# Deferring the evacuation of the early up-projection block pairs and the first operand step of the last token tile around the switch from `k4` to the `wr`/`sp_`/`u2` pools

A Trainium2 kernel in Tile, reviewed for correctness before it was run.

## The reference

~~~python
import jax, jax.numpy as jnp
from jax import lax
import numpy as np
D_MODEL = 1024
BATCH = 1
SEQ = 1024
DEPTH = 1
MIX_WIDTH = D_MODEL
POOL_WIDTH = MIX_WIDTH // 2
POOL_WINDOWS = (2, 4, 8, 16)
N_POOL_GROUPS = len(POOL_WINDOWS)
POOL_GROUP = POOL_WIDTH // N_POOL_GROUPS
NA_WIDTH = MIX_WIDTH - POOL_WIDTH
NA_HEAD_DIM = 64
NA_HEADS = NA_WIDTH // NA_HEAD_DIM
GRID_W = 64
WIN_ROWS = 8
WIN_COLS = 16
COL_BLOCK = 16
COL_BAND = 2 * WIN_COLS
N_COL_BLOCKS = GRID_W // COL_BLOCK
D_FF = 4 * D_MODEL
IN_WIDTH = POOL_WIDTH + 3 * NA_WIDTH
EPS = 1e-6
kernel_name = "hybrid_pool_neighbourhood_attn_block"
def rmsnorm(x, g):
    x32 = x.astype(jnp.float32)
    y = x32 * lax.rsqrt(jnp.mean(jnp.square(x32), axis=-1, keepdims=True) + EPS)
    return y.astype(x.dtype) * g
def pool_mixer(u, w_pool, pool_scale):
    B, T, _ = u.shape
    u32 = u.astype(jnp.float32)
    cs = jnp.concatenate([jnp.zeros((B, 1, POOL_WIDTH), jnp.float32),
                          jnp.cumsum(u32, axis=1)], axis=1)
    t = jnp.arange(T)
    outs = []
    for gi, w in enumerate(POOL_WINDOWS):
        sl = slice(gi * POOL_GROUP, (gi + 1) * POOL_GROUP)
        lo = jnp.clip(t - w // 2, 0, T)
        hi = jnp.clip(t - w // 2 + w, 0, T)
        cs_g = cs[:, :, sl]
        win_sum = jnp.take(cs_g, hi, axis=1) - jnp.take(cs_g, lo, axis=1)
        mean = win_sum / (hi - lo).astype(jnp.float32)[None, :, None]
        outs.append(mean - u32[:, :, sl])
    pooled = jnp.stack(outs, axis=2).astype(u.dtype)
    mixed = jnp.einsum('btgc,gcd->btgd', pooled, w_pool)
    return mixed.reshape(B, T, POOL_WIDTH) * pool_scale
def neighbourhood_attention(q, k, v, rpb):
    B, T, H, dh = q.shape
    rows = T // GRID_W
    kr = min(WIN_ROWS, rows)
    scale = dh ** -0.5
    def to_grid(a):
        return a.reshape(B, rows, GRID_W, H, dh).transpose(0, 3, 1, 2, 4)
    q_g, k_g, v_g = to_grid(q), to_grid(k), to_grid(v)
    cols = np.arange(GRID_W)
    c0 = np.clip(cols - WIN_COLS // 2, 0, GRID_W - WIN_COLS)
    band_start = np.clip(np.arange(N_COL_BLOCKS) * COL_BLOCK - WIN_COLS // 2, 0, GRID_W - COL_BAND)
    key_cols = band_start[:, None] + np.arange(COL_BAND)
    q_cols = (np.arange(N_COL_BLOCKS) * COL_BLOCK)[:, None] + np.arange(COL_BLOCK)
    qc0 = c0[q_cols][:, :, None]
    kc = key_cols[:, None, :]
    col_ok = (kc >= qc0) & (kc < qc0 + WIN_COLS)
    dc_idx = np.clip(kc - q_cols[:, :, None] + WIN_COLS - 1, 0, 2 * WIN_COLS - 2)
    bias_c = rpb[:, :, dc_idx]
    col_ok_b = jnp.asarray(col_ok)[:, :, None, :]
    def row_block(r):
        r0 = jnp.clip(r - kr // 2, 0, rows - kr)
        k_rows = lax.dynamic_slice_in_dim(k_g, r0, kr, axis=2)
        v_rows = lax.dynamic_slice_in_dim(v_g, r0, kr, axis=2)
        k_band = jnp.take(k_rows, key_cols, axis=3)
        v_band = jnp.take(v_rows, key_cols, axis=3)
        q_row = lax.dynamic_index_in_dim(q_g, r, axis=2, keepdims=False)
        q_row = q_row.reshape(B, H, N_COL_BLOCKS, COL_BLOCK, dh)
        s = jnp.einsum('bhjqd,bhijkd->bhjqik', q_row, k_band).astype(jnp.float32) * scale
        dr_idx = r0 + jnp.arange(kr) - r + (WIN_ROWS - 1)
        bias = jnp.take(bias_c, dr_idx, axis=1).transpose(0, 2, 3, 1, 4)
        s = s + bias[None].astype(jnp.float32)
        s = jnp.where(col_ok_b, s, -jnp.inf)
        p = jax.nn.softmax(s.reshape(B, H, N_COL_BLOCKS, COL_BLOCK, kr * COL_BAND), axis=-1)
        p = p.reshape(B, H, N_COL_BLOCKS, COL_BLOCK, kr, COL_BAND).astype(v.dtype)
        o = jnp.einsum('bhjqik,bhijkd->bhjqd', p, v_band)
        return o.reshape(B, H, GRID_W, dh)
    out = lax.map(row_block, jnp.arange(rows))
    return out.transpose(1, 0, 3, 2, 4).reshape(B, T, H * dh)
def setup_inputs(seed: int = 0) -> dict:
    key = jax.random.key(seed)
    ks = jax.random.split(key, 12)
    f32 = jnp.float32
    x = jax.random.normal(ks[0], (BATCH, SEQ, D_MODEL), f32)
    norm_mix_g = 1.0 + 0.02 * jax.random.normal(ks[1], (DEPTH, D_MODEL), f32)
    w_in = jax.random.normal(ks[2], (DEPTH, D_MODEL, IN_WIDTH), f32) * D_MODEL ** -0.5
    w_pool = jax.random.normal(ks[3], (DEPTH, N_POOL_GROUPS, POOL_GROUP, POOL_GROUP), f32) * POOL_GROUP ** -0.5
    pool_scale = 1.0 + 0.1 * jax.random.normal(ks[4], (DEPTH, POOL_WIDTH), f32)
    rpb = 0.5 * jax.random.normal(ks[5], (DEPTH, NA_HEADS, 2 * WIN_ROWS - 1, 2 * WIN_COLS - 1), f32)
    w_out = jax.random.normal(ks[6], (DEPTH, MIX_WIDTH, D_MODEL), f32) * MIX_WIDTH ** -0.5
    norm_mlp_g = 1.0 + 0.02 * jax.random.normal(ks[7], (DEPTH, D_MODEL), f32)
    w_up = jax.random.normal(ks[8], (DEPTH, D_MODEL, D_FF), f32) * D_MODEL ** -0.5
    w_down = jax.random.normal(ks[9], (DEPTH, D_FF, D_MODEL), f32) * D_FF ** -0.5
    final_g = 1.0 + 0.02 * jax.random.normal(ks[10], (D_MODEL,), f32)
    return {"x": x, "norm_mix_g": norm_mix_g, "w_in": w_in, "w_pool": w_pool,
            "pool_scale": pool_scale, "rpb": rpb, "w_out": w_out,
            "norm_mlp_g": norm_mlp_g, "w_up": w_up, "w_down": w_down,
            "final_g": final_g}
def reference(x, norm_mix_g, w_in, w_pool, pool_scale, rpb, w_out,
              norm_mlp_g, w_up, w_down, final_g):
    B, T, _ = x.shape
    for l in range(DEPTH):
        h = rmsnorm(x, norm_mix_g[l])
        proj = h @ w_in[l]
        u = proj[..., :POOL_WIDTH]
        q, k, v = jnp.split(proj[..., POOL_WIDTH:], 3, axis=-1)
        q = q.reshape(B, T, NA_HEADS, NA_HEAD_DIM)
        k = k.reshape(B, T, NA_HEADS, NA_HEAD_DIM)
        v = v.reshape(B, T, NA_HEADS, NA_HEAD_DIM)
        a = pool_mixer(u, w_pool[l], pool_scale[l])
        b = neighbourhood_attention(q, k, v, rpb[l])
        x = x + jnp.concatenate([a, b], axis=-1) @ w_out[l]
        h = rmsnorm(x, norm_mlp_g[l])
        x = x + jnp.square(jax.nn.relu(h @ w_up[l])) @ w_down[l]
    return rmsnorm(x, final_g)
_drawn_inputs = setup_inputs
def setup_inputs(seed=0):
    import zlib
    import numpy as np
    out = dict(_drawn_inputs(seed))
    spreads = {}
    factors = {'norm_mix_g': 4.407, 'norm_mlp_g': 3.445, 'final_g': 2.916}
    for name, (base, spread) in spreads.items():
        noise = np.random.default_rng([zlib.crc32(name.encode()), seed]).standard_normal(out[name].shape)
        drawn = base * np.exp(spread * noise) if base else spread * noise
        out[name] = __import__('jax').numpy.asarray(drawn.astype(out[name].dtype))
    for name, factor in factors.items():
        out[name] = (out[name] * factor).astype(out[name].dtype)
    return out
~~~

## The kernel before

This version passed the check below.

Parts that the change does not touch are left out, as marked.

~~~python
from contextlib import ExitStack
import concourse.bass as bass
import concourse.tile as tile
from concourse import mybir
from concourse.masks import make_identity
from concourse._compat import with_exitstack
F32 = mybir.dt.float32
F32R = mybir.dt.float32r
AF = mybir.ActivationFunctionType
ALU = mybir.AluOpType
PSUM = bass.MemoryType.PSUM
DRAM = bass.MemoryType.DRAM
P = 128
T = 1024
D = 1024
DFF = 4096
NC8 = 8
HALF = 512
WINDOWS = (2, 4, 8, 16)
GW = 64
EPS = 1e-6
BIG = 1e30
BANDS = ((0, 24, 0), (8, 32, 1), (24, 32, 1), (40, 24, 2))
WIDTHS = (24, 32, 24)
WOFF = (0, 24, 56)
WSUM = 80
KR = 12
NPAIR = 16
NARROW, WIDE = 13, 3
EARLY = 4
LOADS, CUTS, STAGGERED = 10, 4, 4
@with_exitstack
def block_kernel(ctx, tc, x, norm_mix_g, w_in, w_pool, pool_scale, rpb, w_out,
# ... lines 34 to 43 left out
    pad0 = ctx.enter_context(tc.tile_pool(name="pad0", bufs=1))
    pad0.tile([P, 88], F32, name="padding0")
    const = ctx.enter_context(tc.tile_pool(name="const", bufs=1))
    dram = ctx.enter_context(tc.tile_pool(name="dram", bufs=1, space=DRAM))
    banks = [tc.tile_pool(name="psum", bufs=2, space=PSUM), tc.tile_pool(name="psum2", bufs=8, space=PSUM)]
    firstp = ExitStack()
    psum = [firstp.enter_context(banks[0])]
    small = ctx.enter_context(tc.tile_pool(name="small", bufs=4))
    pad1 = ctx.enter_context(tc.tile_pool(name="pad1", bufs=1))
    pad1.tile([P, 80], F32, name="padding1")
    ka = ctx.enter_context(tc.tile_pool(name="ka", bufs=2, side="right", reuse_waits="tile"))
    k2 = ctx.enter_context(tc.tile_pool(name="k2", bufs=5, side="right"))
    first = ExitStack()
    kb = first.enter_context(tc.tile_pool(name="kb", bufs=2, side="right"))
    k4 = first.enter_context(tc.tile_pool(name="k4", bufs=1, side="right"))
    def bank(tag):
        return psum[0].tile([P, 512], F32, tag=tag, name=f"ps_{tag}")
    def t2(name, dt=F32):
        return k2.tile([P, 512], dt, tag="k2", name=name)
    def t4(name, dt=F32):
        return k4.tile([P, 1024], dt, tag="k4", name=name, bufs=NARROW)
    def t4w(name, n=1040):
        return k4.tile([P, 1152], F32, tag="k4w", name=name, bufs=WIDE)[:, :n]
    def t16(pool, name):
        return pool.tile([P, 4096], F32R, tag="k16", name=name)
    def r32(ap):
        return ap.bitcast(F32)
    ident = const.tile([P, P], F32, name="ident")
    make_identity(nc, ident)
    mhalf = const.tile([P, 1], F32, name="mhalf")
    nc.gpsimd.memset(mhalf, -0.5)
    psc = const.tile([P, 4], F32, name="psc")
    ef = const.tile([P, 4, 16], F32, name="ef")
# ... lines 77 to 84 left out
    def rstd(ssq):
        ms = small.tile([P, 1], F32, tag="ms", name="ms")
# ... lines 87 to 91 left out
        rs = small.tile([P, 1], F32, tag="rs", name="rs")
        nc.gpsimd.tensor_tensor(out=rs, in0=ms, in1=mhalf, op=ALU.pow)
        return rs
    def sumsq(src, scratch):
        ssq = small.tile([P, 1], F32, tag="ssq", name="ssq")
# ... lines 97 to 105 left out
    def transposed(hn, hi, lo, t0, tags):
        for g in range(2):
# ... lines 108 to 111 left out
            split(hi[g][:, :, t0:t0 + P], lo[g][:, :, t0:t0 + P],
                  pt.rearrange("p (k t) -> p k t", k=4))
    def three(ps, wh, wl, ah, al, first, last, more=False):
        nc.tensor.matmul(ps, wh, ah, start=first, stop=False, skip_group_check=more)
        yield
        nc.tensor.matmul(ps, wh, al, start=False, stop=False, skip_group_check=more)
        yield
        nc.tensor.matmul(ps, wl, ah, start=False, stop=last, skip_group_check=more)
        yield
    later = []
    def step(k):
        if later and k % 4 == 0:
            later.pop(0)()
    def flush():
        while later:
            later.pop(0)()
    def run(steps):
        for k, _ in enumerate(steps):
# ... lines 130 to 132 left out
    vd = dram.tile([T, HALF], F32, name="vd")
    ad = dram.tile([T, D], F32, name="ad")
    di = dram.tile([8, 5, 16, KR, WSUM], F32, name="di")
    df = dram.tile([8, 8, 16, 8, WSUM], F32, name="df")
    x2 = dram.tile([T, D], F32, name="x2")
    us = [dram.tile([NPAIR, P, HALF], F32, name=f"us{i}") for i in range(7)]
    def pieces(hi, lo, src, n, eng=None):
        w = src.shape[1] // n
        for k in range(n):
            sl = slice(k * w, (k + 1) * w)
            later.append(lambda sl=sl: split(hi[:, sl], lo[:, sl], src[:, sl], lo_eng=eng))
    def fetch(col):
        raw = t4("wraw").rearrange("p (c n) -> p c n", c=NC8)
# ... lines 146 to 150 left out
    with ExitStack() as pv:
        vp = pv.enter_context(tc.tile_pool(name="vp", bufs=1))
        hp_ = pv.enter_context(tc.tile_pool(name="hn", bufs=2))
        wvh = vp.tile([P, NC8, HALF], F32R, name="wvh")
        wvl = vp.tile([P, NC8, HALF], F32R, name="wvl")
        gb = vp.tile([P, D], F32, name="gb")
        ones = vp.tile([1, P], F32, name="ones")
        grow = vp.tile([1, D], F32, name="grow")
# ... lines 159 to 166 left out
        tb = pv.enter_context(tc.tile_pool(name="tb", bufs=1))
        p0 = tb.tile([8, 15, 72], F32, name="p0")
        strip = tb.tile([P, 15, 32], F32, name="strip")
# ... lines 170 to 188 left out
        def norm_x(tt):
            hn = hp_.tile([P, D], F32, tag="hn", name="hn")
# ... lines 191 to 210 left out
        tf = tb.tile([P, 15, WSUM], F32, name="tf")
        ti = tb.tile([P, 16, WSUM], F32, name="ti")
# ... lines 213 to 242 left out
        for o in order:
            if isinstance(o, str):
                cols += [512 + int(o[1]) * P, 1024 + int(o[1]) * P]
            else:
                cols.append(o * P)
        weights = [fetch(cols.pop(0))]
        def loaded():
            flush()
            w = weights.pop(0)
            if weights:
                pieces(*weights[0], 2, nc.gpsimd)
            if cols:
                weights.append(fetch(cols.pop(0)))
            return w
        hn = norm_x(1)
        for tt in range(NC8):
# ... lines 259 to 265 left out
            if tt == 3:
                weights.append(fetch(cols.pop(0)))
            if tt == 5:
                pieces(*weights[0], 2, nc.gpsimd)
# ... lines 270 to 283 left out
    def pool_group(g, loaded):
# ... lines 285 to 293 left out
        wg = k2.tile([P, 512], F32, tag="k2", name="wr")[:, :P]
        nc.sync.dma_start(out=wg, in_=w_pool[g])
        wgs = k2.tile([P, 512], F32R, tag="k2", name="wgs")
# ... lines 297 to 323 left out
        while 2 * k < w:
            lo, hi = lo + k, hi - k
            chain.append(lambda k=k, lo=lo, hi=hi: double(k, lo, hi))
            k *= 2
        later.extend(chain + [mean, weights_split, lambda: parts(0), lambda: parts(1)])
        def last():
            mixed[g] = t4("mx")
            for th in range(2):
# ... lines 332 to 334 left out
                nc.scalar.activation(out=mixed[g][:, sl], in_=ps, func=AF.Copy, scale=psc[:, g:g + 1])
        return last
    with ExitStack() as pt_:
        bp = pt_.enter_context(tc.tile_pool(name="bp", bufs=1))
        qk = pt_.enter_context(tc.tile_pool(name="qk", bufs=12))
        sp = pt_.enter_context(tc.tile_pool(name="sp", bufs=4))
        bias = {}
        for e in range(2):
            for rb in range(2):
                bt = bp.tile([P, KR, WSUM], F32, name=f"bias{e}{rb}")
# ... lines 345 to 368 left out
        def tq(name):
            return qk.tile([P, T], F32R, tag="qk", name=name)
# ... lines 371 to 413 left out
        def scores(i):
# ... lines 415 to 425 left out
            s = sp.tile([P, 384], F32, tag="s", name="s")
            mn = small.tile([P, 1], F32, tag="mn", name="mn")
# ... lines 428 to 435 left out
        def softmax(i, s, mn):
            n = KR * BANDS[tiles[i][1]][1]
            sm = small.tile([P, 1], F32, tag="sm", name="sm")
            nc.scalar.activation(out=s[:, :n], in_=s[:, :n], func=AF.Exp,
                                 bias=mn, scale=-1.0, accum_out=sm)
            ri = small.tile([P, 1], F32, tag="ri", name="ri")
# ... lines 442 to 444 left out
        def turned(i, s):
# ... lines 446 to 449 left out
            pth = sp.tile([P, 3, 2, P], F32R, tag="pth", name="pth", bufs=2)
# ... lines 451 to 464 left out
        def gathered(i, po):
# ... lines 466 to 470 left out
            o1 = sp.tile([P, 2, P], F32, tag="o1", name="o1", bufs=2)
# ... lines 472 to 500 left out
        def out_pools():
            wos[1] = t16(kb, "woh"), t16(kb, "wol")
            for th in range(2):
                for n, tt in enumerate(((1, 2, 3, 0), (4, 5, 6, 7))[th]):
# ... lines 505 to 517 left out
                    if th == 0:
                        later.append(lambda g=n: ma[1].append(m_split(mixed[g], 1, tq("msp"))))
                    elif tt < 7:
                        later.append(lambda h=tt - 4: m_attn(h, 0, t4("msp", F32R)))
                if th == 0:
                    flush()
        def filler():
            finish = None
            for o in order[1:]:
# ... lines 527 to 537 left out
                if o == "q3":
                    later.extend(lambda g=g: ma[0].append(m_split(mixed[g], 0, t4("msp", F32R))) for g in range(4))
                    for _ in range(32):
                        next(steps)
                        yield
                    flush()
                    wo_half(0)
                finish = yield from steps
            flush()
            yield from out_pools()
        for e in range(2):
            for rb in range(2):
                load_bias(e, e, rb)
        run(project_qk(0, loaded))
        vraw[0, 0] = load_v(0, 0)
        vhls[0, 0] = split_v(vraw[0, 0], 0)
        vraw[0, 1] = load_v(0, 1)
        fill = enumerate(filler())
        state["done"], state["acc"] = 0, acc
        def pump(upto):
            while state["done"] < upto:
                k = next(fill, None)
                if k is None:
                    return
                state["done"] += 1
                step(k[0])
        soft, turn = {}, {}
        for i in range(len(tiles) + 3):
            if i < len(tiles):
                hp, j, e, rb = tiles[i]
                if (j, e, rb) == (0, 0, 0):
                    bs.append(t4("bt"))
                soft[i], mn = scores(i)
            if i - 2 in soft:
                turn[i - 2] = turned(i - 2, soft.pop(i - 2))
            if i < len(tiles):
                softmax(i, soft[i], mn)
                if i % 4 == 1:
                    v = i // 4 + 1
                    if v < 16:
                        vhls[divmod(v, 4)] = split_v(vraw[divmod(v, 4)], v % 4)
                    if v + 1 < 16:
                        vraw[divmod(v + 1, 4)] = load_v(*divmod(v + 1, 4))
            at = 11 * i if i < 46 else 506 + (i - 46) * 8.4
            pump(at + 5)
            po = values(i - 3, turn.pop(i - 3)) if i - 3 in turn else None
            pump(at + 11)
            if po is not None:
                gathered(i - 3, po)
        for _, k in fill:
            step(0)
        flush()
        m_attn(3, 0, t4("msp", F32R))
    hb = ctx.enter_context(tc.tile_pool(name="hb", bufs=5, reuse_waits="tile"))
    def t_op(pool):
        return pool.tile([P, 2, 4, HALF], F32R, tag="h" if pool is hb else "k16", name="hop")
    ops = {i: t_op(hb) for i in (1, 5, 2, 3, 4)}
    ops.update({i: t_op(ka) for i in (6, 7)})
    raw_early, early = {}, {}
    def load_early(b):
        raw = t4("uraw").rearrange("p (c n) -> p c n", c=NC8)
        nc.sync.dma_start(out=raw, in_=w_up[:, 2 * b * P:(2 * b + 1) * P]
                          .rearrange("(c p) n -> p c n", p=P))
        raw_early[b] = raw
    firstp.close()
    psum[0] = ctx.enter_context(banks[1])
    ctx.enter_context(tc.manual_schedule())
    def bank(name):
        return psum[0].tile([P, 512], F32, tag="b", name=f"ps_{name}")
    lows = []
    def low(key, lo, src, hi):
        lows.append((key, lambda: nc.vector.tensor_tensor(out=lo, in0=src, in1=r32(hi), op=ALU.subtract)))
    def due(*keys):
        while any(k in keys for k, _ in lows):
            lows.pop(0)[1]()
    def vec(out, in0, in1, op):
        nc.vector.tensor_tensor(out=out, in0=in0, in1=in1, op=op)
        if lows:
            lows.pop(0)[1]()
    def cut2(key, hi, lo, src):
        nc.scalar.copy(out=hi, in_=src)
        low(key, lo, src, hi)
    def split_early(b):
        raw, out = raw_early[b], []
        for k in range(2):
            s = t4("us", F32R).rearrange("p (l c n) -> p l c n", l=2, c=4)
            cut2(("us", b, k), s[:, 0], s[:, 1], raw[:, 4 * k:4 * k + 4, :])
            out.append(s)
        early[b] = out
    def product(ps, s, t, more=False):
        for c in range(4):
            run(three(ps, s[:, 0, c], s[:, 1, c], t[:, 0, c], t[:, 1, c], c == 0 and not more, c == 3, more))
    def op_split(i, tsl, src):
        cut2(("op", i), ops[i][:, 0, :, tsl], ops[i][:, 1, :, tsl], src)
    halves = {}
    def raws_of(t0):
        if t0 not in halves:
            if t0 == 3:
                bb = [t2("b"), t2("b")]
            else:
                t = t4("both")
                bb = [t[:, :HALF], t[:, HALF:]]
            halves[t0] = [x.rearrange("p (k t) -> p k t", k=4) for x in bb]
        return halves[t0]
    def turn(hn):
        pts = []
        for g in range(2):
            pt = bank("t")
            for k in range(4):
                c = 4 * g + k
                nc.tensor.transpose(pt[:, k * P:(k + 1) * P], hn[:, c * P:(c + 1) * P], ident)
            pts.append(pt.rearrange("p (k t) -> p k t", k=4))
        return pts
    def operands(pts, tt):
        th, t0 = divmod(tt, 4)
        tsl = slice(t0 * P, (t0 + 1) * P)
        b11, b21 = raws_of(t0)
        if th == 0:
            def first_half():
                for i, b, pv in zip((1, 2), (b11, b21), pts):
                    nc.scalar.copy(out=b, in_=pv)
                    op_split(i, tsl, b)
            return [first_half]
        t1, t2_, b22 = [t2("t").rearrange("p (k t) -> p k t", k=4) for _ in range(3)]
        def sub(i, d, x, y):
            vec(d, x, y, ALU.subtract)
            op_split(i, tsl, d)
        def start():
            nc.scalar.copy(out=b22, in_=pts[1])
            sub(5, t1, pts[0], b11)
        def last():
            due(("op", 7))
            sub(4, b21, t2_, b21)
            op_split(3, tsl, b22)
        return [start, lambda: sub(6, t2_, pts[1], t1), lambda: sub(7, b11, t2_, b11), last]
    acc = state["acc"]
    def load_acc(tt):
        if tt < NC8:
            a = acc[tt] = t4w("acc", D)
            nc.sync.dma_start(out=a, in_=ad[tt * P:(tt + 1) * P, :])
    load_acc(1)
    gb2 = t4w("gb2", D)
    nc.sync.dma_start(out=gb2, in_=norm_mlp_g[0].partition_broadcast(P))
    px, pe, pw, pz = {}, {}, {}, {}
    r11, r12, r21, r22 = {}, {}, {}, {}
    hns, rest = {}, []
    def out_tile(tt):
        while rest:
            rest.pop(0)()
        a = acc[tt]
        for nh in range(2):
            nsl = slice(nh * HALF, (nh + 1) * HALF)
            ps = bank("o")
            run(out_half(mb[tt // 4], wos[1], tt, nh, ps))
            vec(a[:, nsl], ps, a[:, nsl], ALU.add)
        nc.sync.dma_start(out=x2[tt * P:(tt + 1) * P, :], in_=a)
        load_acc(tt + 2)
        hns[tt] = t4("hn2")
        rs = rstd([sumsq(a, hns[tt])])
        rest.append(lambda: nc.vector.scalar_tensor_tensor(out=hns[tt], in0=a, scalar=rs, in1=gb2,
                                                           op0=ALU.mult, op1=ALU.mult))
    def m_second(h):
        m = t4("msp", F32R).rearrange("p (l t) -> p l t", l=2)
        cut2(("mb1", h), m[:, 0], m[:, 1], bs[h][:, HALF:])
        mb[1].append(m)
    def halfway(tt, other=None):
        steps = operands(turn(hns.pop(tt)), tt)
        steps[:] = steps[:2] + rest + ([other] if other else []) + steps[2:]
        rest.clear()
        for s in steps:
            s()
    def relu_square(r):
        nc.scalar.activation(out=r, in_=r, func=AF.Relu)
        nc.scalar.activation(out=r, in_=r, func=AF.Square)
    def early_pair(b):
        due(("us", b, 0), ("us", b, 1), ("op", 1), ("op", 2))
        px[b], pe[b] = bank("x"), bank("e")
        product(px[b], early[b][0], ops[1])
        product(pe[b], early[b][1], ops[2])
    def early_done(b):
        t = t4("r11")
        r, m = t[:, :HALF], t[:, HALF:]
        nc.scalar.copy(out=m, in_=px[b])
        vec(r, pe[b], m, ALU.add)
        relu_square(r)
        nc.scalar.dma_start(out=us[0][b], in_=r)
    m_second(0)
    m_second(1)
    for tt in range(4):
        if tt == 3:
            load_early(0)
        out_tile(tt)
        if tt < 2:
            m_second(tt + 2)
        if tt:
            halfway(tt - 1)
    due(*[("mb1", k) for k in range(4)])
    out_tile(4)
    split_early(0)
    halfway(3)
    load_early(1)
    due(("us", 0, 0), ("us", 0, 1))
    for b in range(EARLY - 1):
        out_tile(5 + b)
        halfway(4 + b, lambda: split_early(b + 1))
        early_pair(b)
        due(("us", b + 1, 0), ("us", b + 1, 1))
        if b + 2 < EARLY:
            load_early(b + 2)
        early_done(b)
    last = EARLY - 1
    while rest:
        rest.pop(0)()
    due(("us", last, 0), ("us", last, 1))
    last_steps = operands(turn(hns.pop(7)), 7)
    early_pair(last)
    last_steps.pop(0)()
    first.close()
    wr = ctx.enter_context(tc.tile_pool(name="wr", bufs=3, side="right", reuse_waits="tile"))
    sp_ = ctx.enter_context(tc.tile_pool(name="sp_", bufs=10, side="right", reuse_waits="tile"))
    u2 = ctx.enter_context(tc.tile_pool(name="u2", bufs=15, side="right", reuse_waits="tile"))
    raws, temps = {}, {}
    def load_up(b):
        raws[b] = wr.tile([P, NC8, 2 * P], F32, tag="raw", name="wraw")
        nc.sync.dma_start(out=raws[b], in_=w_up[:, 2 * b * P:2 * (b + 1) * P]
                          .rearrange("(c p) n -> p c n", p=P))
    for b in range(3):
        load_up(b)
    cuts, left_cuts = {}, {}
    def cut(b, i):
        raw = raws[b]
        a11, a12 = raw[:, 0:4, 0:P], raw[:, 4:8, 0:P]
        a21, a22 = raw[:, 0:4, P:2 * P], raw[:, 4:8, P:2 * P]
        src = {1: a11, 2: a12, 3: a12, 4: a22, 7: a21}.get(i)
        if i == 5:
            src = temps[b] = sp_.tile([P, 4, P], F32, tag="t", name="t", bufs=2)
            vec(src, a21, a22, ALU.add)
        elif i == 6:
            src = temps[b]
            due((b, 5))
            vec(src, src, a11, ALU.subtract)
        elif i == 7:
            vec(src, a11, src, ALU.subtract)
        elif i == 3:
            due((b, 2))
            vec(src, src, temps.pop(b), ALU.subtract)
        s = cuts[b, i] = sp_.tile([P, 2, 4, P], F32R, tag="s", name="s")
        cut2((b, i), s[:, 0], s[:, 1], src)
        left_cuts[b] = left_cuts.get(b, 7 if b >= EARLY else 5) - 1
        if left_cuts[b] == 0 and b + 3 < NPAIR:
            due((b, i))
            load_up(b + 3)
    m1, m5, m16, m167 = {}, {}, {}, {}
    def tu(name):
        return u2.tile([P, HALF], F32, tag="u", name=name)
    def stored(i, b, src):
        nc.sync.dma_start(out=us[i - 1][b], in_=src)
    def relu2(x, y, op=ALU.add):
        r = tu("r")
        vec(r, x, y, op)
        relu_square(r)
        return r
    lazy = []
    def u_sums(b):
        sums = {}
        def one(i, x, y, op):
            def go():
                z = r12[b] if i == 7 else tu("s")
                sums[i] = z
                vec(z, x(), y(), op)
                stored(i, b, z)
            lazy.append(go)
        one(5, lambda: r12[b], lambda: r22[b], ALU.add)
        one(6, lambda: sums[5], lambda: r11[b], ALU.subtract)
        one(7, lambda: r11[b], lambda: r12[b], ALU.subtract)
        one(3, lambda: r21[b], lambda: sums[6], ALU.subtract)
    def multiply(b, i):
        due((b, i), ("op", i))
        s = cuts.pop((b, i))
        if i == 1:
            px[b] = bank("x")
            product(px[b], s, ops[1])
        elif i == 2:
            pe[b] = bank("e")
            product(pe[b], s, ops[2])
        elif i == 5:
            pw[b] = bank("w")
            product(pw[b], s, ops[5])
        elif i == 4:
            pz[b] = bank("z")
            product(pz[b], s, ops[4])
        else:
            product(pw[b] if i == 3 else px[b], s, ops[i], True)
    def copied(ps, name):
        c = tu(name)
        nc.scalar.copy(out=c, in_=ps)
        return c
    def evacuate(b, i):
        if i == 1:
            m1[b] = copied(px[b], "m1")
        elif i == 5:
            m5[b] = copied(pw[b], "m5")
        elif i == 6:
            m16[b] = copied(px[b], "m16")
        elif i == 2:
            r11[b] = relu2(pe[b], m1[b])
            stored(1, b, r11[b])
        elif i == 7:
            m167[b] = copied(px[b], "m167")
            r22[b] = relu2(px[b], m5[b])
            stored(4, b, r22[b])
        elif i == 3:
            r12[b] = relu2(pw[b], m16[b])
            if b < EARLY - 1:
                r11[b] = tu("r11")
                nc.sync.dma_start(out=r11[b], in_=us[0][b])
        else:
            r21[b] = relu2(m167[b], pz[b], ALU.subtract)
            stored(2, b, r21[b])
            u_sums(b)
    wd = w_down.rearrange("(b k p) (j n) -> k j p b n", k=2, p=P, j=2)
    def quarter(*homes):
        ts = [None, None]
        def part(b, n=1):
            k = b // 8
            if ts[k] is None:
                pool = homes[k]
                ts[k] = pool.tile([P, 8, HALF], F32, tag="h" if pool is hb else "k16", name="pq")
            return ts[k][:, b % 8:b % 8 + n, :]
        return part
    def kept(name):
        last = sp_.tile([P, HALF], F32, tag="t", name=name, bufs=2) if name == "m167" else tu(name)
        return [tu(name) for _ in range(3)] + [last]
    qp, qq, qr = quarter(hb, hb), quarter(ka, hb), quarter(ka, hb)
    plan = {
        1: ((0, 0, qp), qp, None, None),
        5: ((0, 1, qq), qp, (qp, qq, qp), None),
        6: ((1, 1, qr), qp, (qp, qr, qp), None),
        3: (None, qr, None, (qq, qr, qq)),
        7: (None, qq, None, None),
        2: ((1, 0, qr), qr, None, (qp, qp, qr)),
        4: (None, qp, None, None),
    }
    order_d = [(i, b) for i in plan for b in range(NPAIR)]
    loaded_u, cut_d = {}, {}
    def load_d(i, b):
        if b % 2:
            return
        if b % 4 == 0:
            loaded_u[i, b // 4] = wr.tile([P, 4, HALF], F32, tag="raw", name="ur")
        u = loaded_u[i, b // 4][:, b % 4:b % 4 + 2]
        if plan[i][0]:
            k, j, dst = plan[i][0]
            nc.sync.dma_start(out=dst(b, 2), in_=wd[k, j][:, b:b + 2, :])
        nc.sync.dma_start(out=u, in_=us[i - 1][b:b + 2].rearrange("b p n -> p b n"))
    def cut_pair(i, b):
        _, right, total, ahead = plan[i]
        u = loaded_u[i, b // 4]
        if total:
            dst, x, y = total
            nc.vector.tensor_tensor(out=dst(b), in0=x(b), in1=y(b), op=ALU.subtract)
        out = []
        for src in (u[:, b % 4:b % 4 + 1, :], right(b)):
            t = sp_.tile([P, 2, HALF], F32R, tag="s", name="st")
            split(t[:, 0:1], t[:, 1:2], src)
            out.append(t)
        cut_d[i, b] = out
        if ahead:
            dst, x, y = ahead
            nc.vector.tensor_tensor(out=dst(b), in0=x(b), in1=y(b), op=ALU.subtract)
    seq = [(0, 5), (0, 6), (1, 5), (1, 6), (0, 7), (0, 3), (0, 4), (2, 5), (2, 6), (1, 7), (1, 3), (1, 4),
           (3, 5), (3, 6), (2, 7), (2, 3), (2, 4), (3, 7), (3, 3), (3, 4)]
    seq += [(b, i) for b in range(EARLY, NPAIR) for i in (1, 5, 6, 2, 7, 3, 4)]
    queue = list(seq)
    for k in range(3):
        cut(*queue.pop(0))
        last_steps.pop(0)()
        if k == 1:
            m1[last] = copied(px[last], "m1")
            r11[last] = relu2(pe[last], m1[last])
            stored(1, last, r11[last])
    loads, splits = order_d[:LOADS], order_d[:CUTS]
    for n, x in enumerate(seq):
        while queue and seq.index(queue[0]) <= n + 5:
            cut(*queue.pop(0))
        multiply(*x)
        if n >= 1:
            evacuate(*seq[n - 1])
        if lazy and x[1] != 7:
            lazy.pop(0)()
        left = len(seq) - 1 - n
        if left <= 5:
            for _ in range(2):
                if loads:
                    load_d(*loads.pop(0))
        if left <= 2:
            cut_pair(*splits.pop(0))
    evacuate(*seq[-1])
    while lazy:
        lazy.pop(0)()
    while lows:
        lows.pop(0)[1]()
    def four(s, t, tt, ps, first, last, more):
        tl = slice(tt * P, (tt + 1) * P)
        run(three(ps[tt], s[:, 0, tl], s[:, 1, tl], t[:, 0], t[:, 1], first and not more, last, more))
    def residual(c, th, j):
        for tt in range(4):
            x = t2("x2t")
            row = (4 * th + tt) * P
            nc.sync.dma_start(out=x, in_=x2[row:row + P, j * HALF:(j + 1) * HALF])
            nc.gpsimd.tensor_tensor(out=c[tt], in0=c[tt], in1=x, op=ALU.add)
    def save(ps, name):
        out = kept(name)
        for tt in range(4):
            nc.scalar.copy(out=out[tt], in_=ps[tt])
        return out
    def added(c, ps):
# ... lines 955 to 969 left out
    def prepared(tt):
        scr = t2("scr")
        q = const.tile([P, 1], F32, name=f"q{tt}")
# ... lines 973 to 976 left out
    def after(i, b):
# ... lines 978 to 991 left out
        elif b == 2:
# ... lines 993 to 996 left out
            elif i == 3:
                residual(c[16], 0, 1)
                misc = hb.tile([P, 4, D], F32, tag="h", name="misc")
# ... lines 1000 to 1012 left out
    for n, (i, b) in enumerate(order_d):
# ... lines 1014 to 1024 left out
        if i == 4 and b >= NPAIR - STAGGERED:
            held[b] = cut_d.pop((i, b))
            continue
        s, t = cut_d.pop((i, b))
        for tt in range(4):
            four(s, t, tt, ps, b == 0, b == NPAIR - 1, more)
        after(i, b)
    for tt in range(4):
# ... lines 1033 to 1038 left out
        ms = small.tile([P, 1], F32, tag="ms", name="ms")
        nc.vector.tensor_tensor(out=ms, in0=ssq, in1=ssq22[tt], op=ALU.add)
        rs = small.tile([P, 1], F32, tag="rs", name="rs")
# ... lines 1042 to 1048 left out
_INS = ['x', 'norm_mix_g', 'w_in', 'w_pool', 'pool_scale', 'rpb', 'w_out',
        'norm_mlp_g', 'w_up', 'w_down', 'final_g']
_OUTS = [((1, 1024, 1024), 'float32')]
def kernel(**inputs):
# ... lines 1053 to 1059 left out
    for name in _INS:
        a = _np.ascontiguousarray(inputs[name])
        arrays[f"in_{name}_dram"] = a
        args.append(nc.dram_tensor(f"in_{name}_dram", a.shape, _mybir.dt.from_np(a.dtype), kind="ExternalInput").ap())
    for i, (shape, dtype) in enumerate(_OUTS):
        dt = _mybir.dt.from_np(_np.dtype(dtype))
        args.append(nc.dram_tensor(f"out_{i}_dram", shape, dt, kind="ExternalOutput").ap())
# ... lines 1067 to 1071 left out
~~~

## The change

The change delays each `early_done(b)` by one trip, so the ScalarE copy and the VectorE add that drain `px[b]` and `pe[b]` no longer wait right behind the matmuls that fill them. The drain of pair `b - 1` now runs inside `halfway(4 + b, other)`, between operand steps. The drain of pair `last - 1` goes between the last transposes and `early_pair(last)`. The operand steps of token tile 7 are left to the loop that makes the first three cuts, so they interleave with the new weight cuts.

~~~diff
--- before.py
+++ after.py
@@ -736,23 +736,25 @@
     split_early(0)
     halfway(3)
     load_early(1)
     due(("us", 0, 0), ("us", 0, 1))
-    for b in range(EARLY - 1):
+    last = EARLY - 1
+    for b in range(last):
         out_tile(5 + b)
-        halfway(4 + b, lambda: split_early(b + 1))
+        def other():
+            if b:
+                early_done(b - 1)
+            split_early(b + 1)
+        halfway(4 + b, other)
         early_pair(b)
         due(("us", b + 1, 0), ("us", b + 1, 1))
         if b + 2 < EARLY:
             load_early(b + 2)
-        early_done(b)
-    last = EARLY - 1
     while rest:
         rest.pop(0)()
-    due(("us", last, 0), ("us", last, 1))
     last_steps = operands(turn(hns.pop(7)), 7)
+    early_done(last - 1)
     early_pair(last)
-    last_steps.pop(0)()
     first.close()
     wr = ctx.enter_context(tc.tile_pool(name="wr", bufs=3, side="right", reuse_waits="tile"))
     sp_ = ctx.enter_context(tc.tile_pool(name="sp_", bufs=10, side="right", reuse_waits="tile"))
     u2 = ctx.enter_context(tc.tile_pool(name="u2", bufs=15, side="right", reuse_waits="tile"))
~~~

## The check

The check is the build for the chip, then a run in the instruction-level simulator with its race detector on. The run must end, and the outputs must be finite and agree with the reference within bounds. The ways it can end:

A. it passes
B. a data race: two accesses to the same memory (SBUF, PSUM or DRAM) that nothing orders, a PSUM bank conflict among them
C. a semaphore race: a wait that different increments can meet, or an increment or clear that is not ordered with a wait and can change what the wait sees
D. deadlock or hang: instructions wait on each other for ever, whether the build finds the cycle, the simulator stops, or the run times out
E. NaN or inf turns up in an output or on the way
F. wrong values: finite, but they differ from the reference by more than the check allows
G. a read of memory that was never written or still holds another tile's data, or an access out of bounds
H. the build refuses the kernel: no space, an operand or instruction that the hardware rules do not allow, or a check of the builder such as low-precision accumulation
I. the chip stops the program with an error

## The review, before the run

**Late binding.** `other` reads `b` when called, but `halfway` calls it in the same trip, so the value is right. `early_done` runs for 0 and 1 inside the loop and for 2 after it. Pair 3 is drained at `k == 1`. Each pair is drained once.

**k4 slots (`bufs=NARROW`, 13).**
- Trip 0 at `split_early(1)`: four `mb[1]` tiles, three `both`, `hn2[5]`, two `us` of pair 0, one `uraw` and two new `us` make 13.
- Trip 1: four `mb[1]`, two `both`, `hn2[6]`, two `us`, one `uraw`, one `r11` and two new `us` make 13.
- Trip 2 needs fewer, because `mb[1]` is finished after `out_tile(7)`.

The pool is full but not over-full.

**PSUM (8 banks).** `px[0..3]` stay live because products 6 and 7 accumulate on them. The new order also holds `pe[b]` across an `out_tile` and a `turn`. At the tail, `px[0..2]`, `pe[2]` and two transposes make six. After `early_done(2)`, `px[3]` and `pe[3]` bring it to seven. This is safe.

**Deferred lows across `first.close()`.** After `halfway(6)` the list holds `op 4` (source `b21`, in k4) and `op 3` (source `b22`, in k2). The `vec` in `early_done(2)` emits `op 4` before the close. `op 3` goes out in the `vec` of `cut(0, 5)` and touches only k2 and hb. No read of a closed pool remains.

**Removed `due(("us", last, ...))`.** The `due` of trip 2 and the one in `early_pair(last)` already cover it.

**Steps of tile 7: the place that deserves the least trust.** For `th == 1`, `operands` returns four steps: `[start, sub 6, sub 7, last]`. Before, one `last_steps.pop(0)()` ran after `early_pair(last)`, and three ran in `for k in range(3): cut(*queue.pop(0)); last_steps.pop(0)()`. One plus three is four.

The change deletes the first pop, and the `range(3)` loop is untouched. Now `k=0` runs `start`, `k=1` runs `sub 6` and `k=2` runs `sub 7`. The inner `last` stays in the list, and no later line touches `last_steps`.

That step holds `sub(4, b21, t2_, b21)` and `op_split(3, tsl, b22)`. For tile 7, `t0` is 3, so `tsl` is columns 384 to 511. The `th == 0` tiles write only `ops[1]` and `ops[2]`, and tiles 4, 5 and 6 write columns 0 to 383 of `ops[3]` and `ops[4]`. Columns 384 to 511 of both, high and low halves, therefore have no writer at all.

The guard `due((b, i), ("op", i))` does not help. It only drains entries already in `lows`, and these were never queued.

**The reader.** `seq[5]` is `(0, 3)`, which runs `product(pw[b] ..., ops[i], True)`. It streams `t[:, 0, c]` and `t[:, 1, c]`, all 512 columns. `(0, 4)` then does the same with `ops[4]`.

Both tiles live in `hb`, opened after the attention pools closed. First-write order 1, 2, 5, 4, 3 with 16 KiB tiles puts `ops[4]` at about 48 KiB and `ops[3]` at about 64 KiB into the region. `bp` (about 15 KiB), `qk` (48 KiB) and `sp` lay there before. Those bytes most likely still belong to earlier tiles, so the simulator should refuse the first read. Any bytes never written would hold NaN.

**Other orderings.** Tile derives the semaphores, including for the `us[0][b]` stores and their reloads. The moved `start` uses only k2, PSUM and hb, all still open.

Chances: A 1%, B 1%, C 1%, D 2%, E 5%, F 3%, G 85%, H 1%, I 1%.

Forecast: G

## The result

The version read memory that it had not written, or went out of bounds.

~~~text
RuntimeError: Attempt to read data for sbuf tensor hop_3649 (id: 597) accessed memory that's potentially conflicting with
  - msp_2980 (line 370, id: 485)
~~~

## The repair

A later version passed the same check. Against the failing version:

~~~diff
--- before.py
+++ after.py
@@ -746,20 +746,21 @@
             split_early(b + 1)
         halfway(4 + b, other)
         early_pair(b)
         due(("us", b + 1, 0), ("us", b + 1, 1))
         if b + 2 < EARLY:
             load_early(b + 2)
     while rest:
         rest.pop(0)()
     last_steps = operands(turn(hns.pop(7)), 7)
-    early_done(last - 1)
     early_pair(last)
+    while lows:
+        lows.pop(0)[1]()
     first.close()
     wr = ctx.enter_context(tc.tile_pool(name="wr", bufs=3, side="right", reuse_waits="tile"))
     sp_ = ctx.enter_context(tc.tile_pool(name="sp_", bufs=10, side="right", reuse_waits="tile"))
     u2 = ctx.enter_context(tc.tile_pool(name="u2", bufs=15, side="right", reuse_waits="tile"))
     raws, temps = {}, {}
     def load_up(b):
         raws[b] = wr.tile([P, NC8, 2 * P], F32, tag="raw", name="wraw")
         nc.sync.dma_start(out=raws[b], in_=w_up[:, 2 * b * P:2 * (b + 1) * P]
                           .rearrange("(c p) n -> p c n", p=P))
@@ -844,19 +845,19 @@
         elif i == 2:
             r11[b] = relu2(pe[b], m1[b])
             stored(1, b, r11[b])
         elif i == 7:
             m167[b] = copied(px[b], "m167")
             r22[b] = relu2(px[b], m5[b])
             stored(4, b, r22[b])
         elif i == 3:
             r12[b] = relu2(pw[b], m16[b])
-            if b < EARLY - 1:
+            if b < EARLY - 2:
                 r11[b] = tu("r11")
                 nc.sync.dma_start(out=r11[b], in_=us[0][b])
         else:
             r21[b] = relu2(m167[b], pz[b], ALU.subtract)
             stored(2, b, r21[b])
             u_sums(b)
     wd = w_down.rearrange("(b k p) (j n) -> k j p b n", k=2, p=P, j=2)
     def quarter(*homes):
         ts = [None, None]
@@ -905,25 +906,27 @@
             out.append(t)
         cut_d[i, b] = out
         if ahead:
             dst, x, y = ahead
             nc.vector.tensor_tensor(out=dst(b), in0=x(b), in1=y(b), op=ALU.subtract)
     seq = [(0, 5), (0, 6), (1, 5), (1, 6), (0, 7), (0, 3), (0, 4), (2, 5), (2, 6), (1, 7), (1, 3), (1, 4),
            (3, 5), (3, 6), (2, 7), (2, 3), (2, 4), (3, 7), (3, 3), (3, 4)]
     seq += [(b, i) for b in range(EARLY, NPAIR) for i in (1, 5, 6, 2, 7, 3, 4)]
     queue = list(seq)
-    for k in range(3):
+    cut(*queue.pop(0))
+    last_steps.pop(0)()
+    last_steps.pop(0)()
+    for b in (last - 1, last):
+        m1[b] = copied(px[b], "m1")
+        r11[b] = relu2(pe[b], m1[b])
+        stored(1, b, r11[b])
         cut(*queue.pop(0))
         last_steps.pop(0)()
-        if k == 1:
-            m1[last] = copied(px[last], "m1")
-            r11[last] = relu2(pe[last], m1[last])
-            stored(1, last, r11[last])
     loads, splits = order_d[:LOADS], order_d[:CUTS]
     for n, x in enumerate(seq):
         while queue and seq.index(queue[0]) <= n + 5:
             cut(*queue.pop(0))
         multiply(*x)
         if n >= 1:
             evacuate(*seq[n - 1])
         if lazy and x[1] != 7:
             lazy.pop(0)()
~~~

## Which parts matter

Each of these was run through the same check:

- only the part of the repair at lines 755 to 757 (from `early_done(last - 1)`) of the failing version: read memory that it had not written, or went out of bounds, as before
- only the part of the repair at lines 914 to 920 (from `for k in range(3):`) of the failing version: passed the check

## Why

**The fault.** For a tile with `th == 1`, `operands` ends in `return [start, lambda: sub(6, t2_, pts[1], t1), lambda: sub(7, b11, t2_, b11), last]`. That is four steps, and each must be called once.

For token tile 7 the passing version called them in two places: one `last_steps.pop(0)()` after `early_pair(last)`, and three in `for k in range(3):`. One plus three is four. The change deleted the first call and left the loop at three.

The loop now runs `start` at `k` 0, the step for operand 6 at `k` 1 and the step for operand 7 at `k` 2. The step `last` stays in the list, and nothing calls it later.

**What goes unwritten.** `last` holds `sub(4, b21, t2_, b21)` and `op_split(3, tsl, b22)`. Tile 7 has `t0` equal to 3, so `tsl` is columns 384 to 511. Tiles 4, 5 and 6 fill columns 0 to 383 of `ops[3]` and `ops[4]`. Columns 384 to 511 have no writer, in either the high or the low half.

**How the message arises.** The sixth and seventh entries of `seq` are `(0, 3)` and `(0, 4)`. Each runs `product`, which streams `t[:, 0, c]` and `t[:, 1, c]`, all 512 columns. The guard `due((b, i), ("op", i))` only empties entries that are already in `lows`.

Both operands are `hop` tiles in `hb`, opened after the attention pools closed. The named `msp` tile comes from line 370, `return qk.tile([P, T], F32R, tag="qk", name=name)`, in one of those closed pools. Since no write claimed these bytes for the `hop` tile, they still belonged to `msp`, and the simulator refused the read.

**The repair.** The part at lines 914 to 920 passed alone, so it holds the cure. It calls `last_steps.pop(0)()` twice after the first cut and once in each of the two trips of `for b in (last - 1, last):`. All four steps run again, and the missing columns are really written; the check is not silenced.

The same part also drains pair `last - 1` beside pair `last`, into tiles of `u2`. The count of calls explains the message; the move of the drain does not. Restoring only the fourth call was not run.

The part at lines 755 to 757 failed as before when applied alone. Its `while lows:` loop can only emit subtractions already queued, and it calls no step of tile 7. It belongs to the rearrangement. With `early_done(last - 1)` gone from that place, its `vec` no longer emits the queued subtraction of `op 4`, whose source `b21` for `t0` 2 lies in `k4`, before `first.close()`. That the full repair would fail without this loop was not run.

The edit to `if b < EARLY - 2:` skips a reload of `r11[last - 1]`, which the new drain already leaves in `u2`. It has nothing to do with this fault, since the version with only the part at 914 to 920 kept the reload and passed.

**Not settled.** The message does not say whether `hop_3649` is `ops[3]` or `ops[4]`. In code order `ops[3]` is read first, but the exact slot addresses are not shown.

## On a chip

Yes, by the code: no wait or test depends on the missing writes, so the matmuls would stream the old bytes in columns 384 to 511 of `ops[3]` and `ops[4]`. The sums that give `r12` and `r21` would be wrong in those columns, with nothing in the kernel to report it. No chip run is shown.

## The review in hindsight

The forecast was right in letter and cause. The deciding step was the count "One plus three is four", followed by listing what the uncalled step would have written and finding the reader at `(0, 3)`.

The address estimate is not confirmed by the message. It put `ops[3]` at about 64 KiB into the region, while its own sizes end `qk` at about 15 + 48 = 63 KiB. On those numbers the first reader, `ops[3]`, would meet `sp`, yet the message names a `qk` tile. Either the layout estimate is off or the refused tile was `ops[4]`. The forecast needed only that the bytes belonged to some earlier tile, so the conclusion stands.

## What to carry to other kernels

When a list of deferred steps is consumed by `pop(0)()` at several places, count the steps that the builder returns and the calls over all trips, and count again after any call is moved or deleted. Here four steps met three calls, and nothing in the kernel asserted that the list ended empty. A guard that empties a queue, such as `due`, does not show that the work was ever queued. For an operand filled slice by slice, name a writer for every slice before the first reader that takes the whole width.
